# A change to a kernel

A Trainium2 kernel in raw Bass. Each change is traced through the code before it is run; then its result is given, and at the end why.

## The inputs

From the reference program:

~~~python
D_MODEL = 1024
BATCH = 1
SEQ = 512
DEPTH = 2
HEAD_DIM = 64
Q_BLOCK = 128
ROPE_THETA = 10000.0
NORM_EPS = 1e-6
A_HEADS = 4
A_V_DIM = 2 * HEAD_DIM
B_HEADS = 8
B_PATTERNS = ((128, 1), (512, 4), (2048, 16))
C_HEADS = 4
C_NOPE_DIM = 64
C_ROPE_DIM = 32
C_V_DIM = 128
C_Q_RANK = 384
C_KV_RANK = 256
D_HEADS = 4
D_HEAD_DIM = 128
MIX_WIDTH = A_HEADS * A_V_DIM + B_HEADS * HEAD_DIM
EVEN_WIDTHS = (A_HEADS * 2 * HEAD_DIM, A_HEADS * 2 * HEAD_DIM, A_HEADS * A_V_DIM,
               B_HEADS * HEAD_DIM, B_HEADS * HEAD_DIM, B_HEADS * HEAD_DIM)
ODD_WIDTHS = (C_Q_RANK, C_KV_RANK, C_ROPE_DIM,
              D_HEADS * D_HEAD_DIM, D_HEADS * D_HEAD_DIM, D_HEADS * D_HEAD_DIM)
EVEN_IN = 3072
ODD_IN = 2208
D_FF = 2816
CONV_WIDTH = 3
N_EVEN = (DEPTH + 1) // 2
N_ODD = DEPTH // 2
kernel_name = "hybrid_diff_dilated_mla_stickbreak_trunk"
_drawn_inputs = setup_inputs
def setup_inputs(seed: int = 0) -> dict:
    key = jax.random.key(seed)
    ks = iter(jax.random.split(key, 32))
    def dense(shape, fan_in):
        return jax.random.normal(next(ks), shape, jnp.float32) * (fan_in ** -0.5)
    def gain(shape):
        return 1.0 + 0.02 * jax.random.normal(next(ks), shape, jnp.float32)
    def small(shape, std):
        return std * jax.random.normal(next(ks), shape, jnp.float32)
    return {
        "x": jax.random.normal(next(ks), (BATCH, SEQ, D_MODEL), jnp.float32),
        "mix_norm_g": gain((DEPTH, D_MODEL)),
        "ffn_norm_g": gain((DEPTH, D_MODEL)),
        "final_norm_g": gain((D_MODEL,)),
        "ab_w_in": dense((N_EVEN, D_MODEL, EVEN_IN), D_MODEL),
        "a_lambda_q1": small((N_EVEN, HEAD_DIM), 0.1),
        "a_lambda_k1": small((N_EVEN, HEAD_DIM), 0.1),
        "a_lambda_q2": small((N_EVEN, HEAD_DIM), 0.1),
        "a_lambda_k2": small((N_EVEN, HEAD_DIM), 0.1),
        "a_subln_g": gain((N_EVEN, A_V_DIM)),
        "ab_w_out": dense((N_EVEN, MIX_WIDTH, D_MODEL), MIX_WIDTH),
        "cd_w_in": dense((N_ODD, D_MODEL, ODD_IN), D_MODEL),
        "c_q_norm_g": gain((N_ODD, C_Q_RANK)),
        "c_w_uq": dense((N_ODD, C_Q_RANK, C_HEADS * (C_NOPE_DIM + C_ROPE_DIM)), C_Q_RANK),
        "c_kv_norm_g": gain((N_ODD, C_KV_RANK)),
        "c_w_ukv": dense((N_ODD, C_KV_RANK, C_HEADS * (C_NOPE_DIM + C_V_DIM)), C_KV_RANK),
        "cd_w_out": dense((N_ODD, MIX_WIDTH, D_MODEL), MIX_WIDTH),
        "ffn_w_up": dense((DEPTH, D_MODEL, 2 * D_FF), D_MODEL),
        "ffn_conv_w": dense((DEPTH, CONV_WIDTH, D_FF), CONV_WIDTH),
        "ffn_conv_b": small((DEPTH, D_FF), 0.01),
        "ffn_w_down": dense((DEPTH, D_FF, D_MODEL), D_FF),
    }
def setup_inputs(seed=0):
    import zlib
    import numpy as np
    out = dict(_drawn_inputs(seed))
    spreads = {}
    factors = {'ffn_norm_g': 2.963,
     'final_norm_g': 2.995,
     'a_lambda_q1': 8.0,
     'a_subln_g': 4.072,
     'c_q_norm_g': 8.0,
     'c_kv_norm_g': 8.0,
     'ffn_conv_b': 8.0}
    for name, (base, spread) in spreads.items():
        noise = np.random.default_rng([zlib.crc32(name.encode()), seed]).standard_normal(out[name].shape)
        drawn = base * np.exp(spread * noise) if base else spread * noise
        out[name] = __import__('jax').numpy.asarray(drawn.astype(out[name].dtype))
    for name, factor in factors.items():
        out[name] = (out[name] * factor).astype(out[name].dtype)
    return out
~~~

## The kernel

This version passes the check below. Parts that the changes do not touch are left out, as marked.

~~~python
import math
from contextlib import ExitStack
import concourse.bass as bass
from concourse import mybir
SEQ, DM, DFF = 512, 1024, 2816
NT = SEQ // 128
KT = DM // 128
# ... lines 8 to 13 stand in the diff
W_IN0 = 0
W_OUT0 = W_IN0 + 16
W_UP0 = W_OUT0 + 4
W_DN0 = W_UP0 + FT
# ... lines 18 to 20 left out
W_C = W_D23 + 2
W_UQ = W_C + 3
W_UKV = W_UQ + 1
W_OUT1 = W_UKV + 1
W_UP1 = W_OUT1 + 4
W_DN1 = W_UP1 + FT
W_ALL = W_DN1 + FT // 2
C_ID, C_GAIN, C_CMUL, C_COS64, C_SIN64, C_COS32, C_SIN32, C_END = 0, 128, 136, 648, 904, 1160, 1288, 1416
M_CAUSAL, M_STRICT, M_DIL, M_END = 0, 128, 256, 768
V_LAM, V_SUB, V_CONV, V_CG, V_END = 0, 256, 384, 384 + 2 * FT * 4, 384 + 2 * FT * 4 + 5
def trunk_program(nc, x_in, weights, consts, masks, vectors, gains, out):
    f32, f32r, bf16 = mybir.dt.float32, mybir.dt.float32r, mybir.dt.bfloat16
    ACT, ALU, AX = mybir.ActivationFunctionType, mybir.AluOpType, mybir.AxisListType
    ds = bass.ds
    n_tiles = W_ALL
    with ExitStack() as ctx:
        def sb(name, shape, dt=f32):
            return ctx.enter_context(nc.sbuf_tensor(name, shape, dt))
        def sem(name):
            return ctx.enter_context(nc.semaphore(name))
        x = sb("x", [128, NT, DM])
        hT_hi = sb("hT_hi", [128, KT, SEQ], f32r)
# ... lines 43 to 51 stand in the diff
        dk = region[:, 0:2048].rearrange("p (c n) -> p c n", c=4)
        c_tok = region[:, 4096:6784].rearrange("p (t n) -> p t n", t=NT)
# ... lines 54 to 57 left out
        v_tok = region[:, 10368:12416].rearrange("p (t n) -> p t n", t=NT)
        k_tok = region[:, 12416:13952].rearrange("p (t n) -> p t n", t=NT)
# ... lines 60 to 65 stand in the diff
        stage_mem = sb("stage", [128, 1024])
        d_sums = stage_mem[:, :].rearrange("p (a n) -> p a n", a=2)
        mix = stage_mem[:, :].rearrange("p (a n) -> p a n", a=2)
        qk = sb("qk", [128, 4, SEQ])
        def stage_q(t):
# ... lines 71 to 78 stand in the diff
        ident_bf = sb("ident_bf", [128, 128], bf16)
# ... lines 80 to 98 left out
        cos64 = cst[:, C_COS64:C_COS64 + 256].rearrange("p (t d) -> p t d", t=NT)
# ... lines 100 to 111 stand in the diff
        gain_loaded, out_stored = sem("gain_loaded"), sem("out_stored")
        w_loaded = [sem("w_loaded0"), sem("w_loaded1")]
        w_hi_ready, w_lo_ready, mm_done = sem("w_hi_ready"), sem("w_lo_ready"), sem("mm_done")
        first_loaded, warm_ready = sem("first_loaded"), sem("warm_ready")
# ... lines 116 to 120 left out
        x_done = sem("x_done")
        ss_ready, var_ready, sd_ready = sem("ss_ready"), sem("var_ready"), sem("sd_ready")
        src_ready = sem("src_ready")
        turned, turn_hi, turn_lo = sem("turned"), sem("turn_hi"), sem("turn_lo")
        part_low, part_sum = sem("part_low"), sem("part_sum")
        head_high, head_low = sem("head_high"), sem("head_low")
        rope_ready, qk_turned, qT_ready, kT_ready = sem("rope_ready"), sem("qk_turned"), sem("qT_ready"), sem("kT_ready")
        scores_ready, max_ready, exp_ready, mult_ready = sem("scores_ready"), sem("max_ready"), sem("exp_ready"), sem("mult_ready")
        pT_ready, pT_copied, pv_ready, o_ready = sem("pT_ready"), sem("pT_copied"), sem("pv_ready"), sem("o_ready")
# ... lines 130 to 136 stand in the diff
        d_k, latent_sum, dv_copied, c_copied, c_squared, c_turned, c_hi, c_lo, q_scaled, kv_scaled, c_roped = (
            sem(n) for n in ("d_k", "latent_sum", "dv_copied", "c_copied", "c_squared", "c_turned", "c_hi", "c_lo",
# ... lines 139 to 148 left out
            def mark(self, ins):
                ins.then_inc(self.steps, 1)
                self.n += 1
                return self.n
            def wait(self, value):
                self.eng.wait_ge(self.steps, self.shift + value)
            def link(self, ins):
                self.wait(self.mark(ins))
            def loop(self, i, turns, marks):
                start, self.shift = self.n, i * marks
                def end():
                    assert self.n - start == marks, self.n - start
                    self.n, self.shift = start + turns * marks, 0
                return end
        def load_x(eng, t):
            eng.dma_start(x[:, t, :], x_in[0, t * 128:(t + 1) * 128, :]).then_inc(x_loaded[t], 16)
        def norm_base(k):
            return 4 * (k - 1)
        def unit(k):
            return k // 2, k % 2, 128 * (k // 2 + 1)
# ... lines 169 to 174 stand in the diff
                  11: (("q", 3, BOTH),), 12: (("kv", 0, (0,)), ("kv", 1, (0,))), 13: (("kv", 0, (1,)), ("kv", 1, (1,))),
# ... lines 176 to 228 left out
        def _(pool):
# ... lines 230 to 237 left out
            def split_range(a, b):
                b = min(b, n_tiles)
                if a >= b:
                    return
                if a % 2:
                    split_lo(a, 1)
                    a += 1
                if b - a >= 2:
                    with pool.Fori(0, (b - a) // 2) as j:
                        for slot in range(2):
                            split_lo(2 * j + (a + slot), slot)
                if (b - a) % 2:
                    split_lo(b - 1, 0)
# ... lines 251 to 280 left out
            for c in range(0, 1024, LO_COLS):
                cols = slice(c, c + LO_COLS)
                ins = pool.tensor_tensor(w_lo[:, W_OUT0 % 2, cols], w_raw[:, W_OUT0 % 2, cols],
# ... lines 284 to 291 stand in the diff
            pool.wait_ge(c_copied, 8)
# ... lines 293 to 295 left out
            c4, s4 = cos32.unsqueeze(2), sin32.unsqueeze(2)
# ... lines 297 to 311 left out
            ins.then_inc(c_roped, 1)
# ... lines 313 to 319 stand in the diff
            def split_hi(slot, fill, used=UNIT):
                sc.wait_ge(w_loaded[slot], 16 * fill)
                sc.activation(w_hi[:, slot, 0:used], w_raw[:, slot, 0:used], ACT.Copy).then_inc(w_hi_ready, 1)
# ... lines 323 to 328 left out
            def split_after(n):
                if n + 2 < n_tiles:
                    sc.wait_ge(mm_done, 4 * (n + 1))
                    split_hi(n % 2, n // 2 + 2)
            def split_after_in_loop(i, n0):
                sc.wait_ge(mm_done, 8 * i + 4 * (n0 + 1))
                split_hi(n0 % 2, i + (n0 // 2 + 2))
            gains_asked = [0]
            def load_gain():
                g = gains_asked[0]
                sc.dma_start(gain[:, :], gains[:, g, :]).then_inc(gain_loaded, 16)
                gains_asked[0] += 1
# ... lines 341 to 353 left out
            def square(k, t):
                if k == 0:
                    sc.wait_ge(x_loaded[t], 16)
                else:
                    sc.wait_ge(x_done, norm_base(k) + t + 1)
                if t >= 1:
                    sc.wait_ge(ss_ready, 4 * k + t)
# ... lines 361 to 372 stand in the diff
                turns[0] += 1
            def norm(k, n):
# ... lines 375 to 380 left out
                turn_tile(0)
# ... lines 382 to 394 stand in the diff
                              ps[:, bank, :].rearrange("p (j n) -> p j n", j=4), ACT.Copy).then_inc(half_hi, 1)
            def late_half(l):
                n0, place = (W_OUT1, 0) if l else (W_OUT0, 4)
# ... lines 398 to 505 left out
            def attention_c(h, g):
# ... lines 507 to 510 left out
                for k in range(9):
# ... lines 512 to 515 left out
                    if k >= 1:
# ... lines 517 to 545 stand in the diff
                sc.wait_ge(mm_done, 4 * n1)
# ... lines 547 to 615 left out
            sc.preload_act_table_set("sqrt_and_others")
# ... lines 617 to 623 stand in the diff
            sc.preload_act_table_set("natural_log_exp_and_others")
# ... lines 625 to 702 left out
            sc.preload_act_table_set("sqrt_and_others")
# ... lines 704 to 710 stand in the diff
                if t >= 2:
# ... lines 712 to 737 left out
        def _(ve):
# ... lines 739 to 771 left out
            def split_part(m, slot, a, b, last):
                ve.wait_ge(w_hi_ready, m + 1)
                ins = ve.tensor_tensor(w_lo[:, slot, a:b], w_raw[:, slot, a:b], w_hi[:, slot, a:b].bitcast(f32),
# ... lines 775 to 786 stand in the diff
                part = x[:, t, 512:1024]
                ve.tensor_tensor(part, part, ps[:, 4 + t, :], ALU.add).then_inc(x_done, 1)
# ... lines 789 to 797 left out
            def scale_x(k, t, dst):
                if dst is xn and t >= 2:
# ... lines 800 to 808 stand in the diff
                    for t in range(3):
# ... lines 810 to 826 left out
                tile_variance(k, 3)
# ... lines 828 to 834 stand in the diff
# ... lines 835 to 981 left out
            def late_first(n, t):
                ve.wait_ge(mm_done, 4 * n + (1, 2, 3, 6)[t])
# ... lines 984 to 1017 stand in the diff
                    ve.tensor_tensor(hT_lo[:, places, :], act[:, ds(kt, count), :], hT_hi[:, places, :].bitcast(f32),
                                     ALU.subtract).then_inc(act_lo[l], count)
# ... lines 1020 to 1236 left out
        def _(pe):
# ... lines 1238 to 1241 left out
            def turn_tile(t, source, ready, bank=None):
                bank = 2 * t if bank is None else bank
                for j in range(KT):
                    if j % 4 == 0:
                        ready(t, j // 4)
                    ins = pe.transpose(ps[:, bank + j // 4, 128 * (j % 4):128 * (j % 4) + 128], source(t, j), ident)
                    if j % 4 == 3:
                        ins.then_inc(turned, 1)
            def turn(source, ready):
                for t in range(NT):
# ... lines 1252 to 1260 stand in the diff
                for step in ("A0", "A1", "A2", "B0", "B1", "A3", "x0", "B2", "x1", "B3"):
# ... lines 1262 to 1286 left out
                    for k, m in products:
# ... lines 1288 to 1290 left out
                        bank = t + (4 if step[0] == "B" else a_bank)
                        ins = pe.matmul(ps[:, bank, :], h[:, k0 + k, t * 128:(t + 1) * 128],
                                        w[:, slot, k * 512:(k + 1) * 512], start=first and (k, m) == products[0],
                                        stop=(step[0] == "B" or a_bank == 0) and (k, m) == products[-1])
# ... lines 1295 to 1306 stand in the diff
                        products = [(k, m) for m in ((0, 1, 2) if half else (0, 2, 1)) for k in range(KT)]
                    else:
                        products = [(k, m) for k in range(KT) for m in range(3)]
                    for k, m in products:
                        if half == 0 and s == 0 and (k, m) == (0, 1):
                            pe.wait_ge(w_lo_ready, tile + 1)
# ... lines 1313 to 1322 stand in the diff
                        ins.then_inc(mm_done, 2)
                    elif s == 0:
                        turn_xn(2)
                turns[0] += 1
                norms[0] += 1
            def tokens_tile(slot, first, last, k0, nk, width, banks, before=None, offset=0, inc=1):
                for t in range(NT):
                    if before:
                        before(t)
                    for k in range(nk):
                        for n, (h, w) in enumerate(PASSES):
                            ins = pe.matmul(ps[:, banks[t], 0:width], h[:, k0 + k, t * 128:(t + 1) * 128],
                                            w[:, slot, k * width:(k + 1) * width],
# ... lines 1336 to 1345 stand in the diff
                pe.wait_ge(turn_lo, 8 * (turns[0] - 1) + 2 * t + 2)
# ... lines 1347 to 1543 left out
            def attention_c(h, g):
# ... lines 1545 to 1566 left out
                if g == 8:
# ... lines 1568 to 1609 stand in the diff
                                  2 * i + (n1 + b + 2), 8 * i + 4 * (b + 2))
# ... lines 1611 to 1845 left out
def _weight_tiles(ab_w_in, ab_w_out, cd_w_in, c_w_uq, c_w_ukv, cd_w_out, ffn_w_up, ffn_w_down):
    import numpy as np
    def tiles(a):
        a = a.transpose(1, 0, 2).reshape(128, -1)
        out = np.zeros((1, 128, UNIT), np.float32)
        out[0, :, :a.shape[1]] = a
        return out
# ... lines 1853 to 1860 left out
    def output(w, early):
        w = w.reshape(2, 4, 128, 2, 512)
        return [tiles(w[h, :, :, c, :]) for h in (early, 1 - early) for c in range(2)]
# ... lines 1864 to 1871 stand in the diff
# ... lines 1872 to 1914 left out
~~~

## The check

Each version is built for the chip and then run in the instruction-level simulator with its race detector on. The run must end, and the outputs must be finite and agree with the reference within bounds. A version can fail by a data race, a semaphore race, a deadlock, NaN or inf, wrong values, a read of memory that it has not written, or a refusal by the build. The simulator fills memory that was never written with NaN and refuses most reads of bytes that still belong to an earlier tile.

## Change 1, to the kernel above

~~~diff
--- before.py
+++ after.py
@@ -8,6 +8,9 @@
 FT = DFF // 128
 UNIT = 2048
 LO_COLS = 512
+REGION = 17024
+PAIRS = FT // 2
+LAST = PAIRS - 1
 IN_COLS = 4 * 384
 EPS = 1e-6
 LAM_INIT = 0.8 - 0.6 * math.exp(-0.3 * 0)
@@ -43,9 +46,10 @@
         hT_lo = sb("hT_lo", [128, KT, SEQ], f32r)
         w_raw = sb("w_raw", [128, 2, UNIT])
         w_hi = sb("w_hi", [128, 2, UNIT], f32r)
+        w_lo_at = nc.sbuf_base
         w_lo = sb("w_lo", [128, 2, UNIT], f32r)
         region_at = nc.sbuf_base
-        region = sb("region", [128, 17024])
+        region = sb("region", [128, REGION])
         y = region[:, 0:12288].rearrange("p (t n) -> p t n", t=NT)
         act = region[:, 0:FT * SEQ].rearrange("p (j n) -> p j n", j=FT)
         final = region[:, 0:4096].rearrange("p (t n) -> p t n", t=NT)
@@ -60,6 +64,7 @@
         oT_hi, oT_lo = (nc.alloc_sbuf_tensor_at(n, [128, 4, SEQ], f32r, offset=region_at + 4 * at)
                         for n, at in (("oT_hi", 13952), ("oT_lo", 2048)))
         c_tmp = region[:, 16000:17024].rearrange("p (a n) -> p a n", a=2)
+        assert nc.sbuf_base == region_at + 4 * REGION
         xn = sb("xn", [128, 2, DM])
         probs = xn[:, 0, :].rearrange("p (a n) -> p a n", a=2)
         probsT = xn[:, 1, :].rearrange("p (a n) -> p a n", a=2)
@@ -71,8 +76,11 @@
             return qk[:, t, 0:128].rearrange("p (m d) -> p m d", m=2)
         def stage_k(t):
             return qk[:, t, 128:256].rearrange("p (m d) -> p m d", m=2)
+        late_at = nc.sbuf_base - 4 * 2 * SEQ
         tmp = sb("tmp", [128, 2, SEQ])
         gain = sb("gain", [128, DM])
+        cst_at = nc.sbuf_base
+        assert cst_at == late_at + 4 * 3 * DM
         cst = sb("cst", [128, C_END])
         vec = sb("vec", [128, V_END])
         mask_bf = sb("mask_bf", [128, M_END], bf16)
@@ -100,12 +108,29 @@
         sin64 = cst[:, C_SIN64:C_SIN64 + 256].rearrange("p (t d) -> p t d", t=NT)
         cos32 = cst[:, C_COS32:C_COS32 + 128].rearrange("p (t d) -> p t d", t=NT)
         sin32 = cst[:, C_SIN32:C_SIN32 + 128].rearrange("p (t d) -> p t d", t=NT)
-        first_hi = nc.alloc_sbuf_tensor_at("first_hi", [128, 4, SEQ], f32r, offset=region_at + 4 * 12288)
-        first_lo = nc.alloc_sbuf_tensor_at("first_lo", [128, 4, SEQ], f32r, offset=region_at + 4 * (12288 + 4 * SEQ))
         masks_f32 = region[:, 12288:12288 + M_END]
         split_at = region_at + 4 * (12288 + M_END)
         q_split, k_high, k_low = (nc.alloc_sbuf_tensor_at(n, [128, 2, SEQ], f32r, offset=split_at + 4 * 2 * SEQ * j)
                                   for j, n in enumerate(("q_split", "k_high", "k_low")))
+        spare_at = nc.sbuf_base
+        spare = sb("spare", [128, 1536])
+        def at(name, shape, offset, dt=f32r):
+            return nc.alloc_sbuf_tensor_at(name, shape, dt, offset=offset)
+        xn_at, act_end = region_at + 4 * REGION, region_at + 4 * FT * SEQ
+        T_PLACES = ((xn_at, xn_at + 4096), (xn_at + 8192, cst_at + 4 * C_CMUL), (act_end, act_end + 4096))
+        t_hi = [at(f"t_hi{j}", [128, 4, 256], a) for j, (a, b) in enumerate(T_PLACES)]
+        t_lo = [at(f"t_lo{j}", [128, 4, 256], b) for j, (a, b) in enumerate(T_PLACES)]
+        t_raw = [at(f"t_raw{j}", [128, 4, 256], b, f32) for j, (a, b) in enumerate(T_PLACES)]
+        z = region[:, 13312:15104]
+        p1 = (region[:, 15104:15360], vec[:, 0:256])
+        S_PLACES = ((region_at + 4 * 15360, late_at), (late_at + 4 * 1536, spare_at))
+        s_hi = [at(f"s_hi{j}", [128, 1536], a) for j, (a, b) in enumerate(S_PLACES)]
+        s_lo = [at(f"s_lo{j}", [128, 1536], b) for j, (a, b) in enumerate(S_PLACES)]
+        s_raw = [at(f"s_raw{j}", [128, 1536], b, f32) for j, (a, b) in enumerate(S_PLACES)]
+        s1_raw = [at(f"s1_raw{j}", [128, 512], w_lo_at + 4 * (UNIT * j + 1536), f32) for j in range(2)]
+        raw_h = region[:, 14 * SEQ:FT * SEQ].rearrange("p (j n) -> p j n", j=KT)
+        t3_raw = region[:, 12 * SEQ:14 * SEQ].rearrange("p (k n) -> p k n", k=4)
+        z1, z2 = z[:, 512:1024], z[:, 0:512]
         ps = ctx.enter_context(nc.psum_tensor("ps", [128, 8, 512], f32))
         x_loaded = [sem(f"x_loaded{t}") for t in range(NT)]
         ident_loaded, cst_loaded, vec_loaded, mask_loaded = sem("ident_loaded"), sem("cst_loaded"), sem("vec_loaded"), sem("mask_loaded")
@@ -130,7 +155,12 @@
         mix_ready = sem("mix_ready")
         conv_started, conv_done, silu_ready = [[sem(f"{n}{l}") for l in range(2)] for n in
                                                ("conv_started", "conv_done", "silu_ready")]
-        val_bank_free = [sem(f"val_bank_free{l}") for l in range(2)]
+        raw_copied, t_summed, t_high, t_low = [[sem(f"{n}{l}") for l in range(2)] for n in
+                                               ("raw_copied", "t_summed", "t_high", "t_low")]
+        s_summed, s_high, s_low, s4_low = [[sem(f"{n}{l}") for l in range(2)] for n in
+                                           ("s_summed", "s_high", "s_low", "s4_low")]
+        product_done, p1_copied, combined, act_done = [[sem(f"{n}{l}") for l in range(2)] for n in
+                                                       ("product_done", "p1_copied", "combined", "act_done")]
         act_hi, act_lo = [[sem(f"{n}{l}") for l in range(2)] for n in ("act_hi", "act_lo")]
         o_hi = sem("o_hi")
         half_turned, half_hi, half_lo, early_added = sem("half_turned"), sem("half_hi"), sem("half_lo"), sem("early_added")
@@ -169,6 +199,7 @@
         X_STEPS, A_FREE, B_FREE = (4, 5, 7, 8), 6, 8
         FIRST_BANK = (6, 7, 2, 3)
         FIRST_TURN = (0, 2, 4, 0)
+        PLAIN_TURN, MLP_TURN = (0, 2, 4, 6), (0, 2, 4, 0)
         BOTH = (0, 1)
         D_PROJECT = {0: (0, 5), 1: (5, 10), 2: (10, 15), 3: (15, 20), 4: (20, 24), 5: (24, 28), 6: (28, 32)}
         D_FILL = {7: (("q", 0, (0,)),), 8: (("q", 1, (0,)),), 9: (("q", 0, (1,)), ("q", 1, (1,))), 10: (("q", 2, BOTH),),
@@ -284,8 +315,28 @@
                                          w_hi[:, W_OUT0 % 2, cols].bitcast(f32), ALU.subtract)
             ins.then_inc(first_out_low, 1)
             rope_group(7)
+            def low(dst, raw, high):
+                return pool.tensor_tensor(dst, raw, high.bitcast(f32), ALU.subtract)
+            def block_lows(l, n0):
+                with pool.Fori(1, PAIRS) as i:
+                    for half in range(2):
+                        tile = 2 * i + (half - 2)
+                        pool.wait_ge(w_hi_ready, 2 * i + (n0 + half + 1))
+                        for a in (0, 512):
+                            low(w_lo[:, half, a:a + 512], w_raw[:, half, a:a + 512], w_hi[:, half, a:a + 512])
+                        pool.wait_ge(s_summed[l], tile + 1)
+                        low(w_lo[:, half, 1024:1536], w_raw[:, half, 1024:1536], w_hi[:, half, 1024:1536])\
+                          .then_inc(w_lo_ready, 1)
+                        pool.wait_ge(s_high[l], 2 * tile + 1)
+                        low(w_lo[:, half, 1536:UNIT], s1_raw[half][:, :], w_hi[:, half, 1536:UNIT]).then_inc(s_low[l], 1)
+                        pool.wait_ge(s_high[l], 2 * tile + 2)
+                        for a in (0, 512):
+                            low(s_lo[half][:, a:a + 512], s_raw[half][:, a:a + 512], s_hi[half][:, a:a + 512])\
+                              .then_inc(s_low[l], 1)
             pool.wait_ge(w_lo_ready, W_OUT0 + 1)
-            split_range(W_OUT0 + 1, W_C + 2)
+            split_range(W_OUT0 + 1, W_UP0 + 2)
+            block_lows(0, W_UP0)
+            split_range(W_DN0, W_C + 2)
             split_lo(W_C + 2, (W_C + 2) % 2, 1440, 480)
             split_lo(W_UQ, W_UQ % 2, 1152, 384)
             split_lo(W_UKV, W_UKV % 2, 1536)
@@ -313,7 +364,9 @@
             pool.wait_ge(out_low, 3)
             pool.tensor_tensor(w_lo[:, W_OUT1 % 2, 1536:UNIT], w_raw[:, W_OUT1 % 2, 1536:UNIT],
                                w_hi[:, W_OUT1 % 2, 1536:UNIT].bitcast(f32), ALU.subtract).then_inc(w_lo_ready, 1)
-            split_range(W_OUT1 + 1, n_tiles)
+            split_range(W_OUT1 + 1, W_UP1 + 2)
+            block_lows(1, W_UP1)
+            split_range(W_DN1, n_tiles)
         @block.scalar
         def _(sc):
             own = Own(sc, act_own)
@@ -361,12 +414,16 @@
                 sc.activation(tmp[:, :, :].rearrange("p a n -> p (a n)"), x[:, t, :], ACT.Square,
                               accum_out=ss[:, t:t + 1]).then_inc(ss_ready, 1)
             turns = [0]
-            def turn_tile(t):
+            def turn_tile(t, banks=PLAIN_TURN):
                 for g in range(2):
-                    b = 2 * t + g
-                    sc.wait_ge(turned, 8 * turns[0] + b + 1)
+                    sc.wait_ge(turned, 8 * turns[0] + 2 * t + g + 1)
                     sc.activation(hT_hi[:, 4 * g:4 * g + 4, t * 128:(t + 1) * 128],
-                                  ps[:, b, :].rearrange("p (j n) -> p j n", j=4), ACT.Copy).then_inc(turn_hi, 1)
+                                  ps[:, banks[t] + g, :].rearrange("p (j n) -> p j n", j=4), ACT.Copy).then_inc(turn_hi, 1)
+            def copy_raw(l, t):
+                for g in range(2):
+                    sc.activation(raw_h[:, 4 * g:4 * g + 4, t * 128:(t + 1) * 128],
+                                  ps[:, MLP_TURN[t] + g, :].rearrange("p (j n) -> p j n", j=4), ACT.Copy)\
+                      .then_inc(raw_copied[l], 1)
             def turn():
                 for t in range(NT):
                     turn_tile(t)
@@ -382,13 +439,19 @@
                 turn_tile(1)
                 square(k, 2)
                 root(k, 2, eps[:, 0:1])
+                before_mlp = k in (1, 3)
+                if before_mlp:
+                    copy_raw(k // 2, 0)
                 square(k, 3)
                 root(k, 3, eps[:, 0:1])
                 sc.wait_ge(mm_done, 4 * n + B_FREE)
                 split_hi((n + 1) % 2, (n + 1) // 2 + 2)
                 turn_tile(2)
-                turn_tile(3)
+                turn_tile(3, MLP_TURN if before_mlp else PLAIN_TURN)
                 turns[0] += 1
+                if before_mlp:
+                    for t in (2, 1, 3):
+                        copy_raw(k // 2, t)
             def half_high(count, bank, place, t):
                 sc.wait_ge(half_turned, count)
                 sc.activation(hT_hi[:, place:place + 4, t * 128:(t + 1) * 128],
@@ -517,29 +580,65 @@
                         copy_turned(g, k - 1)
             def mlp(l, n0):
                 n1 = n0 + FT
-                def pair(i, before_last_split=None):
-                    for s in range(2):
-                        sc.wait_ge(mm_done, 8 * i + 4 * n0 + 2 * s + 2)
-                        col = V_CONV + l * FT * 4 + 4 * s
-                        sc.activation(qk[:, s, :], ps[:, s, :], ACT.Identity,
-                                      scale=vec[:, ds(8 * i + (col + 2), 1)],
-                                      bias=vec[:, ds(8 * i + (col + 3), 1)]).then_inc(conv_started[l], 1)
-                    split_after_in_loop(i, n0)
+                def gate_start(i, s, source):
+                    col = V_CONV + l * FT * 4 + 4 * s
+                    sc.activation(qk[:, s, :], source, ACT.Identity, scale=vec[:, ds(8 * i + (col + 2), 1)],
+                                  bias=vec[:, ds(8 * i + (col + 3), 1)]).then_inc(conv_started[l], 1)
+                def silu(i):
                     for s in range(2):
                         sc.wait_ge(conv_done[l], 2 * i + s + 1)
-                        sc.activation(qk[:, 2 + s, :], qk[:, s, :], ACT.Silu).then_inc(silu_ready[l], 1)
-                    if before_last_split:
-                        before_last_split()
-                    split_after_in_loop(i, n0 + 1)
-                    sc.wait_ge(silu_ready[l], 2 * i + 2)
+                        sc.activation(qk[:, s, :], qk[:, s, :], ACT.Silu).then_inc(silu_ready[l], 1)
+                def block_high(i, half):
+                    sc.wait_ge(mm_done, 8 * i + 4 * (n0 + half - 1))
+                    sc.wait_ge(w_loaded[half], 16 * i + 16 * (n0 // 2 + 1))
+                    sc.activation(w_hi[:, half, 0:1536], w_raw[:, half, 0:1536], ACT.Copy).then_inc(w_hi_ready, 1)
+                def sum_highs(i, half):
+                    sc.wait_ge(s_summed[l], 2 * i + (half - 1))
+                    sc.activation(w_hi[:, half, 1536:UNIT], s1_raw[half][:, :], ACT.Copy).then_inc(s_high[l], 1)
+                    sc.activation(s_hi[half][:, :], s_raw[half][:, :], ACT.Copy).then_inc(s_high[l], 1)
+                def copy_p1(i, half):
+                    sc.wait_ge(product_done[l], 4 * i + (2 * half - 3))
+                    sc.activation(p1[half], ps[:, 4 * half + 3, 0:256], ACT.Copy).then_inc(p1_copied[l], 1)
                 def first_highs():
-                    sc.wait_ge(val_bank_free[l], 2 + 4)
+                    sc.wait_ge(act_done[l], 2)
+                    sc.wait_ge(product_done[l], 4 * LAST)
                     for u in (0, 2):
-                        sc.activation(first_hi[:, u:u + 2, :], act[:, u:u + 2, :], ACT.Copy).then_inc(act_hi[l], 2)
-                    sc.preload_act_table_set("sqrt_and_others")
-                with sc.Fori(0, FT // 2 - 1) as i:
+                        sc.activation(hT_hi[:, u:u + 2, :], act[:, u:u + 2, :], ACT.Copy).then_inc(act_hi[l], 2)
+                def pair(i, last=False):
+                    block_high(i, 1)
+                    copy_p1(i, 0)
+                    sum_highs(i, 1)
+                    if last:
+                        split_after(n1 - 2)
+                    else:
+                        block_high(i + 1, 0)
+                    copy_p1(i, 1)
+                    if not last:
+                        sum_highs(i + 1, 0)
+                    sc.wait_ge(combined[l], 2 * i + 1)
+                    for s in range(2):
+                        gate_start(i, s, (z1, z2)[s])
+                    silu(i)
+                    if last:
+                        first_highs()
+                        sc.preload_act_table_set("sqrt_and_others")
+                        split_after(n1 - 1)
+                        load_gain()
+                for j, summed in enumerate((1, 3, 4)):
+                    sc.wait_ge(t_summed[l], summed)
+                    sc.activation(t_hi[j][:, :, :], t_raw[j][:, :, :], ACT.Copy).then_inc(t_high[l], 1)
+                for s in range(2):
+                    sc.wait_ge(mm_done, 4 * n0 + 2 * s + 2)
+                    gate_start(0, s, ps[:, 6 + s, :])
+                block_high(1, 0)
+                sum_highs(1, 0)
+                silu(0)
+                sc.wait_ge(t_summed[l], 4)
+                sc.wait_ge(mm_done, 4 * (n0 + 2))
+                sc.activation(hT_hi[:, 0:4, 256:512], t3_raw, ACT.Copy).then_inc(t_high[l], 1)
+                with sc.Fori(1, LAST) as i:
                     pair(i)
-                pair(FT // 2 - 1, first_highs)
+                pair(LAST, last=True)
                 def halves(u0, kt, slot, count=4):
                     sc.activation(hT_hi[:, 4 * slot + u0:4 * slot + u0 + count, :], act[:, ds(kt, count), :], ACT.Copy)\
                       .then_inc(act_hi[l], count)
@@ -617,7 +716,6 @@
             late_half(0)
             norm(1, W_OUT0 + 2)
             sc.preload_act_table_set("silu_and_others")
-            load_gain()
             mlp(0, W_UP0)
             norm(2, W_DQK - 2)
             load_gain()
@@ -704,7 +802,6 @@
             late_half(1)
             norm(3, W_OUT1 + 2)
             sc.preload_act_table_set("silu_and_others")
-            load_gain()
             mlp(1, W_UP1)
             for t in range(NT):
                 sc.wait_ge(front_added, t + 1)
@@ -775,12 +872,12 @@
                                        ALU.subtract)
                 if last:
                     ins.then_inc(w_lo_ready, 1)
-            def lows(b):
+            def lows(b, banks):
                 t, g = b // 2, b % 2
                 ve.wait_ge(turn_hi, 8 * turns[0] + b + 1)
                 hi = hT_hi[:, 4 * g:4 * g + 4, t * 128:(t + 1) * 128]
                 ve.tensor_tensor(hT_lo[:, 4 * g:4 * g + 4, t * 128:(t + 1) * 128],
-                                 ps[:, b, :].rearrange("p (j n) -> p j n", j=4), hi.bitcast(f32),
+                                 ps[:, banks[t] + g, :].rearrange("p (j n) -> p j n", j=4), hi.bitcast(f32),
                                  ALU.subtract).then_inc(turn_lo, 1)
             def add_to_x(n, t):
                 ve.wait_ge(mm_done, 4 * n + X_STEPS[t])
@@ -800,9 +897,9 @@
                     ve.wait_ge(turned, 8 * turns[0] + 2 * (t - 1))
                 ve.scalar_tensor_tensor(xn[:, t % 2, :] if dst is xn else dst[:, t, :], x[:, t, :],
                                         rstd[:, t:t + 1], gain[:, :], ALU.mult, ALU.mult).then_inc(src_ready, 1)
-            def tile_lows(t):
-                lows(2 * t)
-                lows(2 * t + 1)
+            def tile_lows(t, banks=PLAIN_TURN):
+                lows(2 * t, banks)
+                lows(2 * t + 1, banks)
             def norm(k, n):
                 after_output = k in (1, 3)
                 if after_output:
@@ -828,7 +925,7 @@
                 own.link(rsqrt(3))
                 scale_x(k, 3, xn)
                 tile_lows(2)
-                tile_lows(3)
+                tile_lows(3, MLP_TURN if after_output else PLAIN_TURN)
                 turns[0] += 1
             def head_lows(g, heads=(0, 1), between=None):
                 for m in heads:
@@ -984,34 +1081,102 @@
                 part = x[:, t, 0:512]
                 ve.tensor_tensor(part, part, ps[:, t, :], ALU.add)
             def mlp(l, n0):
-                ve.sem_inc(val_bank_free[l], 2)
+                ve.sem_inc(combined[l], 1)
                 n1 = n0 + FT
-                def pair(i, before_values=None):
+                def convolve(i, sources):
                     for s in range(2):
                         col = V_CONV + l * FT * 4 + 4 * s
                         ve.wait_ge(conv_started[l], 2 * i + s + 1)
-                        own.link(ve.scalar_tensor_tensor(qk[:, s, 1:SEQ], ps[:, s, 0:SEQ - 1],
+                        own.link(ve.scalar_tensor_tensor(qk[:, s, 1:SEQ], sources[s][:, 0:SEQ - 1],
                                                          vec[:, ds(8 * i + (col + 1), 1)], qk[:, s, 1:SEQ],
                                                          ALU.mult, ALU.add))
-                        ve.scalar_tensor_tensor(qk[:, s, 2:SEQ], ps[:, s, 0:SEQ - 2], vec[:, ds(8 * i + col, 1)],
+                        ve.scalar_tensor_tensor(qk[:, s, 2:SEQ], sources[s][:, 0:SEQ - 2], vec[:, ds(8 * i + col, 1)],
                                                 qk[:, s, 2:SEQ], ALU.mult, ALU.add).then_inc(conv_done[l], 1)
-                    if before_values:
-                        before_values()
+                def block_sums(i, half):
+                    a11, a12, a22, a21 = (w_raw[:, half, 512 * j:512 * j + 512] for j in range(4))
+                    s1, (s2, s3, s4) = s1_raw[half][:, :], (s_raw[half][:, 512 * j:512 * j + 512] for j in range(3))
+                    ve.wait_ge(mm_done, 8 * i + 4 * (n0 + half - 1))
+                    ve.wait_ge(w_loaded[half], 16 * i + 16 * (n0 // 2 + 1))
+                    first = own.mark(ve.tensor_tensor(s1, a21, a22, ALU.add))
+                    ve.tensor_tensor(s3, a11, a21, ALU.subtract)
+                    own.wait(first)
+                    own.link(ve.tensor_tensor(s2, s1, a11, ALU.subtract))
+                    ve.tensor_tensor(s4, a12, s2, ALU.subtract).then_inc(s_summed[l], 1)
+                def fourth_low(i, half):
+                    ve.wait_ge(s_high[l], 4 * i + (2 * half - 2))
+                    ve.tensor_tensor(s_lo[half][:, 1024:1536], s_raw[half][:, 1024:1536],
+                                     s_hi[half][:, 1024:1536].bitcast(f32), ALU.subtract).then_inc(s4_low[l], 1)
+                def two(bank):
+                    return ps[:, bank, :].rearrange("p (a n) -> p a n", a=2)
+                def combine_block(i, half, last=False):
+                    b = 4 * half
+                    if not last:
+                        ve.wait_ge(product_done[l], 4 * i + (2 * half - 2))
+                    else:
+                        ve.wait_ge(mm_done, 4 * n1)
+                    ve.wait_ge(p1_copied[l], 2 * i + (half - 1))
+                    own.link(ve.tensor_tensor(z[:, 512:1536].rearrange("p (a n) -> p a n", a=2)[:, :, 0:256], two(b),
+                                              p1[half].unsqueeze(1).broadcast_to([128, 2, 256]), ALU.add))
+                    ve.wait_ge(mm_done, 8 * i + 4 * (n0 + half + 1))
+                    u34 = z[:, 1280:1792].rearrange("p (a n) -> p a n", a=2)
+                    own.link(ve.tensor_tensor(u34, two(b + 1),
+                                              z[:, 1024:1280].unsqueeze(1).broadcast_to([128, 2, 256]), ALU.add))
+                    ve.tensor_tensor(z[:, 0:1536].rearrange("p (a n) -> p a n", a=2)[:, :, 0:256], two(b + 2), u34, ALU.add)
+                    ve.tensor_tensor(z[:, 256:512], ps[:, b + 1, 256:512], z[:, 1280:1536], ALU.add)\
+                      .then_inc(combined[l], 1)
+                def multiply(i):
+                    ve.wait_ge(combined[l], 2 * i + 2)
                     for s in range(2):
                         ve.wait_ge(silu_ready[l], 2 * i + s + 1)
-                        ve.wait_ge(mm_done, 8 * i + 4 * (n0 + 1) + 2 * s + 2)
-                        ve.tensor_tensor(act[:, ds(2 * i + s, 1), :], ps[:, 2 + s:3 + s, :], qk[:, 2 + s:3 + s, :],
-                                         ALU.mult).then_inc(val_bank_free[l], 1)
+                        ve.tensor_tensor(act[:, ds(2 * i + s, 1), :], (z1, z2)[s].unsqueeze(1), qk[:, s:s + 1, :],
+                                         ALU.mult).then_inc(act_done[l], 1)
                 def first_lows():
                     for u in (0, 2):
                         ve.wait_ge(act_hi[l], u + 2)
-                        ve.tensor_tensor(first_lo[:, u:u + 2, :], act[:, u:u + 2, :], first_hi[:, u:u + 2, :].bitcast(f32),
+                        ve.tensor_tensor(hT_lo[:, u:u + 2, :], act[:, u:u + 2, :], hT_hi[:, u:u + 2, :].bitcast(f32),
                                          ALU.subtract).then_inc(act_lo[l], 2)
-                with ve.Fori(0, FT // 2 - 1) as i:
-                    end = own.loop(i, FT // 2 - 1, 2)
+                def pair(i, last=False):
+                    block_sums(i, 1)
+                    fourth_low(i, 1)
+                    if not last:
+                        block_sums(i + 1, 0)
+                    combine_block(i, 0)
+                    if not last:
+                        fourth_low(i + 1, 0)
+                    convolve(i, (z1, z2))
+                    if last:
+                        first_lows()
+                    combine_block(i, 1, last)
+                    multiply(i)
+                ve.wait_ge(raw_copied[l], 8)
+                b11, b12, b21, b22 = (raw_h[:, 4 * k:4 * k + 4, 256 * t:256 * t + 256] for k in range(2) for t in range(2))
+                first = own.mark(ve.tensor_tensor(t_raw[0][:, :, :], b12, b11, ALU.subtract))
+                own.wait(first)
+                ve.sem_inc(t_summed[l], 1)
+                ve.tensor_tensor(t3_raw, b22, b12, ALU.subtract).then_inc(t_summed[l], 1)
+                own.link(ve.tensor_tensor(t_raw[1][:, :, :], b22, t_raw[0][:, :, :], ALU.subtract))
+                ve.sem_inc(t_summed[l], 1)
+                ve.tensor_tensor(t_raw[2][:, :, :], b21, t_raw[1][:, :, :], ALU.subtract).then_inc(t_summed[l], 1)
+                for j in range(3):
+                    ve.wait_ge(t_high[l], j + 1)
+                    ve.tensor_tensor(t_lo[j][:, :, :], t_raw[j][:, :, :], t_hi[j][:, :, :].bitcast(f32), ALU.subtract)\
+                      .then_inc(t_low[l], 1)
+                convolve(0, (ps[:, 6, :], ps[:, 7, :]))
+                block_sums(1, 0)
+                fourth_low(1, 0)
+                for s in range(2):
+                    ve.wait_ge(silu_ready[l], s + 1)
+                    ve.wait_ge(mm_done, 4 * (n0 + 1) + 2 * s + 2)
+                    ins = ve.tensor_tensor(act[:, s:s + 1, :], ps[:, 4 + s:5 + s, :], qk[:, s:s + 1, :], ALU.mult)
+                ins.then_inc(combined[l], 1)
+                ve.wait_ge(t_high[l], 4)
+                ve.tensor_tensor(hT_lo[:, 0:4, 256:512], t3_raw, hT_hi[:, 0:4, 256:512].bitcast(f32), ALU.subtract)\
+                  .then_inc(t_low[l], 1)
+                with ve.Fori(1, LAST) as i:
+                    end = own.loop(i - 1, LAST - 1, 10)
                     pair(i)
                     end()
-                pair(FT // 2 - 1, first_lows)
+                pair(LAST, last=True)
                 def lows_of(done, u0, kt, slot, count=4):
                     ve.wait_ge(act_hi[l], done)
                     places = slice(4 * slot + u0, 4 * slot + u0 + count)
@@ -1252,9 +1417,13 @@
                     turn_tile(t, source, ready)
                 turns[0] += 1
             norms = [0]
-            def turn_xn(t):
+            def turn_xn(t, bank=None):
                 turn_tile(t, lambda t, j: xn[:, t % 2, j * 128:(j + 1) * 128],
-                          lambda t, g: pe.wait_ge(src_ready, src_base() + t + 1) if g == 0 else None)
+                          lambda t, g: pe.wait_ge(src_ready, src_base() + t + 1) if g == 0 else None, bank)
+            def in_tile(blocked, k, s):
+                if not blocked:
+                    return 256 * k + 128 * s
+                return 128 * k if s == 0 else 1024 + 128 * ((k + 4) % KT)
             def src_base():
                 return 4 * norms[0]
             def last_two(n, a_part, b_part, b_ready=None, a_bank=4, a_ready=None):
@@ -1295,12 +1464,14 @@
                     ins.then_inc(mm_done, 1)
             def final_norm():
                 return norms[0] == 4
-            def first_tile(tile):
-                slot = tile % 2
+            def first_tile(tile, l=None):
+                slot, blocked, bank = tile % 2, l is not None, 0 if l is None else 6
                 pe.wait_ge(w_hi_ready, tile + 1)
                 for half, s in ((0, 0), (0, 1), (1, 0), (1, 1)):
                     if half == 0:
                         pe.wait_ge(turn_lo, 8 * turns[0] + 4)
+                        if blocked:
+                            pe.wait_ge(x_done, norm_base(norms[0]) + 3 + s)
                     else:
                         pe.wait_ge(turn_hi, 8 * turns[0] + 8)
                     if s == 0:
@@ -1313,10 +1484,12 @@
                         if half and s == 0 and (k, m) == (0, 2):
                             pe.wait_ge(turn_lo, 8 * turns[0] + 8)
                         if half == 0 and s == 1 and (k, m) == (4, 0):
-                            turn_xn(3)
+                            if blocked:
+                                pe.wait_ge(raw_copied[l], 2)
+                            turn_xn(3, MLP_TURN[3] if blocked else None)
                         h, w = PASSES[m]
-                        ins = pe.matmul(ps[:, s, 256 * half:256 * half + 256],
-                                        w[:, slot, k * 256 + 128 * s:k * 256 + 128 * s + 128],
+                        col = in_tile(blocked, k, s)
+                        ins = pe.matmul(ps[:, bank + s, 256 * half:256 * half + 256], w[:, slot, col:col + 128],
                                         h[:, k, 256 * half:256 * half + 256],
                                         start=(k, m) == products[0], stop=(k, m) == products[-1])
                     if half:
@@ -1336,10 +1509,11 @@
                                             start=first and k == 0 and n == 0,
                                             stop=last and k == nk - 1 and n == 2)
                     ins.then_inc(mm_done, inc)
-            def channels(slot, s, bank, pitch=256):
+            def channels(slot, s, bank, blocked=False):
                 for k in range(KT):
+                    col = in_tile(blocked, k, s)
                     for n, (h, w) in enumerate(PASSES):
-                        ins = pe.matmul(bank, w[:, slot, k * pitch + 128 * s:k * pitch + 128 * s + 128], h[:, k:k + 1, :],
+                        ins = pe.matmul(bank, w[:, slot, col:col + 128], h[:, k:k + 1, :],
                                         start=k == 0 and n == 0, stop=k == KT - 1 and n == 2)
                 ins.then_inc(mm_done, 2)
             def tok_ready(t):
@@ -1568,42 +1742,75 @@
                     early_product(1, W_OUT1, 4, 4, 2)
                     turn_heads(9, 1)
             def mlp(l, n0):
-                def pair(i, first=False):
-                    for half in range(2):
-                        if first and half == 0:
-                            first_tile(n0)
-                            continue
-                        pe.wait_ge(w_lo_ready, 2 * i + (n0 + half + 1))
-                        for s in range(2):
-                            if half:
-                                pe.wait_ge(val_bank_free[l], 2 * i + s + 1)
-                            channels(half, s, ps[:, 2 * half + s:2 * half + s + 1, :])
-                    pe.wait_ge(conv_done[l], 2 * i + 2)
-                pair(0, first=True)
-                with pe.Fori(1, FT // 2) as i:
-                    pair(i)
                 n1 = n0 + FT
-                def down_tile(slot, parts, last, wait_w, wait_lo, beside=False):
+                def weights_of(half, name):
+                    if name in ("A11", "A12", "A22", "S1"):
+                        j = ("A11", "A12", "A22", "S1").index(name)
+                        return tuple(w[:, half, 512 * j:512 * j + 512] for w in (w_hi, w_lo))
+                    j = ("S2", "S3", "S4").index(name)
+                    return tuple(w[half][:, 512 * j:512 * j + 512] for w in (s_hi, s_lo))
+                def moving(name):
+                    if name in ("T1", "T2", "T4"):
+                        j = ("T1", "T2", "T4").index(name)
+                        return t_hi[j][:, :, :], t_lo[j][:, :, :]
+                    k, t = {"B11": (0, 0), "T3": (0, 256), "B21": (4, 0), "B22": (4, 256)}[name]
+                    return tuple(h[:, k:k + 4, t:t + 256] for h in (hT_hi, hT_lo))
+                PARTS = {1: ("A11", "B11", 3, 0), 2: ("A12", "B21", 0, 0), 3: ("S4", "B22", 2, 256),
+                         4: ("A22", "T4", 2, 0), 5: ("S1", "T1", 1, 256), 6: ("S2", "T2", 0, 256), 7: ("S3", "T3", 1, 0)}
+                def product(half, p):
+                    left, right, bank, col = PARTS[p]
+                    (wh, wl), (th, tl) = weights_of(half, left), moving(right)
+                    for k in range(4):
+                        for n, (w, t) in enumerate(((wh, th), (wh, tl), (wl, th))):
+                            ins = pe.matmul(ps[:, 4 * half + bank, col:col + 256], w[:, 128 * k:128 * k + 128], t[:, k, :],
+                                            start=k == 0 and n == 0, stop=k == 3 and n == 2)
+                    return ins
+                def block_tile(i, half, first=False, last=False):
+                    pe.wait_ge(combined[l], 2 * i + (half - 1))
+                    pe.wait_ge(w_lo_ready, 2 * i + (n0 + half + 1))
+                    product(half, 1).then_inc(product_done[l], 1)
+                    product(half, 2)
+                    for p in (7, 3, 5, 6, 4) if last else (3, 5, 6, 4, 7):
+                        if p == 3:
+                            pe.wait_ge(s4_low[l], 2 * i + (half - 1))
+                        elif p in (5, 6, 7):
+                            pe.wait_ge(s_low[l], 6 * i + 3 * (half - 2) + (p - 4))
+                        if first and p != 3:
+                            pe.wait_ge(t_low[l], {5: 1, 6: 2, 4: 3, 7: 4}[p])
+                        ins = product(half, p)
+                        if p == (7 if last else 6):
+                            ins.then_inc(product_done[l], 1)
+                    ins.then_inc(mm_done, 4)
+                first_tile(n0, l)
+                pe.wait_ge(w_lo_ready, n0 + 2)
+                pe.wait_ge(raw_copied[l], 4)
+                for s in range(2):
+                    channels(1, s, ps[:, 4 + s:5 + s, :], True)
+                pe.wait_ge(raw_copied[l], 8)
+                block_tile(1, 0, first=True)
+                block_tile(1, 1)
+                with pe.Fori(2, LAST) as i:
+                    block_tile(i, 0)
+                    block_tile(i, 1)
+                block_tile(LAST, 0)
+                block_tile(LAST, 1, last=True)
+                def down_tile(slot, parts, last, wait_w, wait_lo):
                     pe.wait_ge(w_lo_ready, wait_w)
                     pe.wait_ge(act_lo[l], wait_lo)
                     for c, units, first, stop, incs in parts:
                         for t in range(NT):
-                            if beside and t == 2:
-                                pe.wait_ge(val_bank_free[l], 2 + FT)
                             for u in units:
                                 for n, (h, w) in enumerate(PASSES):
-                                    if beside:
-                                        a = first_lo[:, u, :] if n == 2 else first_hi[:, u, :]
-                                    else:
-                                        a = h[:, 4 * slot + u, :]
-                                    ins = pe.matmul(ps[:, 4 * c + t, :], a[:, t * 128:(t + 1) * 128],
+                                    ins = pe.matmul(ps[:, 4 * c + t, :], h[:, 4 * slot + u, t * 128:(t + 1) * 128],
                                                     w[:, slot, u * 512:(u + 1) * 512],
                                                     start=first and u == units[0] and n == 0,
                                                     stop=stop and u == units[-1] and n == 2)
                             if incs[t]:
                                 ins.then_inc(mm_done, incs[t])
                 every, four = (1, 1, 1, 1), (0, 1, 2, 3)
-                down_tile(0, [(0, four, True, False, every)], False, n1 + 1, 4, beside=True)
+                pe.wait_ge(combined[l], 2 * LAST + 1)
+                down_tile(0, [(0, four, True, False, every)], False, n1 + 1, 4)
+                pe.wait_ge(combined[l], 2 * LAST + 2)
                 with pe.Fori(0, 2) as i:
                     for b in range(2):
                         down_tile(1 - b, [(0, four, False, False, every)], False,
@@ -1864,8 +2071,12 @@
     def channels(w, width=256):
         w = w.reshape(KT, 128, -1)
         return [tiles(w[:, :, c:c + width]) for c in range(0, w.shape[2], width)]
+    def blocks(w):
+        w = w.reshape(KT, 128, -1)
+        return [tiles(np.concatenate([w[a:a + 4, :, c + f:c + f + 128] for f, a in ((0, 0), (0, 4), (128, 4), (128, 0))]))
+                for c in range(0, w.shape[2], 256)]
     def mlp(l):
-        gate, val = channels(ffn_w_up[l][:, :DFF]), channels(ffn_w_up[l][:, DFF:])
+        gate, val = blocks(ffn_w_up[l][:, :DFF]), blocks(ffn_w_up[l][:, DFF:])
         up = [t for pair in zip(gate, val) for t in pair]
         units = [ffn_w_down[l].reshape(FT, 128, DM)[k, :, 512 * c:512 * c + 512] for c in range(2) for k in range(FT)]
         return up + [tiles(np.stack(units[u:u + 4])) for u in range(0, 2 * FT, 4)]
~~~

### Trace

1. Hunks in order.
- Constants `REGION`, `PAIRS=11`, `LAST=10`.
- New aliases by offset: `t_hi/t_lo/t_raw`, `s_hi/s_lo/s_raw`, `s1_raw`, `raw_h`, `t3_raw`, `z`, `p1`. New tensor `spare`, 6 KiB per partition. `first_hi/first_lo` and `val_bank_free` are removed.
- About a dozen semaphore pairs are added.
- Pool gains `block_lows`.
- Scalar: `turn_tile` takes banks, and `copy_raw` and a new `mlp` appear. `load_gain` moves into the last pair.
- Vector: `block_sums`, `fourth_low`, `combine_block`, `multiply`.
- PE: a Strassen-Winograd `block_tile`, and `first_tile` on banks 6 and 7.
- Host: `blocks` lays gate and value tiles out as A11, A12, A22, A21.

2. Algebra. Blocks are f halves by K halves. `for f, a in ((0,0),(0,4),(128,4),(128,0))` gives A11, A12, A22, A21 at columns 0, 512, 1024, 1536. S1=A21+A22, S2=S1−A11, S3=A11−A21, S4=A12−S2. T1=B12−B11, T3=B22−B12, T2=B22−T1, T4=B21−T2 (sign-flipped). The generator order is `for k in range(2) for t in range(2)`: b11, b12, b21, b22. Winograd has U2=P1+P6, U3=U2+P7, U4=U2+P5, C11=P1+P2, C12=U4+P3, C21=U3−P4 with T4=T2−B21, so +P4 here, and C22=U3+P5. The signs fit.

3. PSUM places: bank0 = P2 | P6, bank1 = P7 | P5, bank2 = P4 | P3, bank3 = P1. `combine_block` first writes a-stride 512 from z[512]: z[512:768]=P2+P1=C11, z[1024:1280]=P6+P1=U2. Then u34 is z[1280:1536]=P7+U2=U3 and z[1536:1792]=P5+U2=U4. The third write goes to z[0:256]=P4+U3=C21 and z[768:1024]: its view `z[:,0:1536]` with a=2 has pitch 768, so z[768:1024]=P3+U4=C12. z[256:512]=P5+U3=C22. z1=z[512:1024] holds C11|C12, z2 holds C21|C22. Correct. z has 1792 columns, 13312 to 15104; the last column used is 1791.

4. Does one bank see two open groups? P6 starts in bank 0 after P2 stopped, and clearing bits leaves data. Groups run sequentially, so the partial sums hold.

5. Memory. Region ends at 17024. act is 22·512=11264, and act_end holds t_hi[2] and t_lo[2] at 11264..13312. z is 13312..15104, p1[0] 15104..15360, s_hi[0] from 15360 for 1536 = 16896. These fit. raw_h is 14·512=7168..11264, i.e. act units 14 to 21; t3_raw is 6144..7168, units 12 and 13. act unit 12 is first written in pair 6, long after. xn at region end is 2048 columns, 8192 bytes: t_hi[0] and t_lo[0] fill it, and t_hi[1] goes to xn_at+8192, the tensor after xn, `stage` (4096 bytes). Lines between 60 and 65 may hold the declarations; the diff shows `probsT` directly before `stage`. t_lo[1] sits at cst column 136, C_CMUL, 1024 columns to 1160; COS32 starts at 1160. It overwrites C_CMUL, COS64 and SIN64 in mlp 0.

6. Are COS64, SIN64 and C_CMUL read after mlp 0? Layer 1 uses cos32 at 1160. CMUL could belong to the dilated attention of layer 0 (head group B). The names suggest so; the reading lines are left out. p1[1] is vec[:,0:256], V_LAM, the lambda of the even layer, likewise used once. With DEPTH 2 there is one even layer.

7. late_at = base after qk − 4·1024, which is the last two qk rows, qk[:,2:4]. The assert `cst_at == late_at + 4*3*DM` gives 1024 qk, 1024 tmp, 1024 gain. s_hi[0] is 15360 in region; s_lo[0]=late_at, 1536 columns: qk[2:4] and tmp[0]. s_hi[1] is late_at+4·1536: tmp[1] and gain. s_lo[1] is spare. SiLU is now in place in qk[:,0:2], so qk rows 2 and 3 are free. tmp is written by `square`, before; gain is read by `scale_x`, before mlp. The next gain load must follow the last read of s_hi[1]: `load_gain()` comes after `split_after(n1-1)`, which waits `mm_done` 4·n1, met only when the last `block_tile` finishes. That closes the gain question.

8. w_lo slot columns 1536..2048 hold s1_raw, then w_lo for S1. `block_sums(i,half)` writes s1_raw after `mm_done` ≥ 8i+4(n0+half−1): for (1,0), 4·n0+4, tile n0 done, whose slot is 0 when n0 is even. W_UP0=20 is even; W_UP1 parity must be even as the previous code used slot `half`. Done tile n0 used all of w_lo slot 0, so the write is ordered. The Pool low for S1 reads s1_raw and writes the same bytes in place, after `s_high` 2·tile+1, tile 0 for (1,0). Vector S2 reads s1_raw, but `s_summed` comes after S4, which follows S2. In order.

9. w_raw reload: who refills slot while A21 and A11 are still being read by Vector? The load issuer (SP lines left out) waits on the lo count. The last Pool `w_lo_ready` for a tile comes after `s_summed[l] ≥ tile+1`, so S sums have read w_raw before it. That covers A21.

10. `w_hi_ready` counts: `block_high` one each. In Pool, tile for i=1, half=0 waits 2+n0+1=n0+3: the third tile's high. Right. `w_loaded` waits 16·i+16(n0/2+1): i=1 gives fill n0/2+2 loads, tile n0+2 in slot 0 is load number n0/2+2. Right. LAST: `block_high(LAST,1)` is the last up tile, index n0+21. `split_after(n1-2)` then waits mm_done 4(n1−1) and splits tile n1. Good; `block_lows` covers i 1..10 = 20 tiles, n0+2..n0+21.

11. `combined` counts: `sem_inc` 1, then the first multiply +1 → 2. Then each combine +1. `block_tile(1,0)` waits 2+0−1=1: banks 0..3, met at once. `block_tile(1,1)` waits 2: banks 4..7 freed after the tile-0 values were multiplied and conv 0 read banks 6, 7. `block_tile(2,0)` waits 3: after combine (1,0). gate_start waits 2i+1: i=1 → 3. multiply waits 2i+2=4. Right. z reuse: combine(i,1) writes z1 while gate_start reads it on Scalar? In Vector order, `convolve` waits both `conv_started`, so both gate reads are done; convolve's own z reads precede on the same engine. The `own.link` waits in `convolve` and `combine_block` cover this vector write-after-read. The next combine (i+1,0) follows `multiply`, which reads z, and the `own` waits of `block_sums` lie between.

12. Scalar gate_start (i=2) writes qk[:,0] while multiply(1) reads it? It waits `combined` 5, incremented by combine(2,0), after multiply(1) in Vector order. Vector completion in order; closed. p1[0] reuse: copy_p1(2,0) waits product_done 4·2−3=5: product 1 of block (2,0), which followed `combined` 3, set after z reads p1. Closed.

13. `product_done` counts: two per tile. combine(1,0) waits 4+0−2=2, combine(1,1) 4: P1 and P6 done. But which products are finished? P2 and P6 in bank 0, P1 in bank 3. Order 3,5,6: P6 increments, then 4 (bank 2) and 7 (bank 1) run while Vector reads bank 0. No conflict. Scalar copy_p1 reads bank 3 while PE writes bank 0. Good. In the last tile order is 7,3,5,6,4 and 7 increments; combine waits `mm_done` 4·n1. `first_highs` waits product_done 4·LAST=40: tiles 20×2=40, the last at P7 of (10,1).

14. Does `first_highs` overwrite hT_hi[:,0:4] while later products read B11, B22, T3? act units 0..3 go to hT places 0..3: B11 (P1) and T3 (P7) lie there; P7 last done is 40th. B21, B22 are places 4..7. P1, P2 and P7 precede. Fine, hence the reordering. The Vector `first_lows` writes hT_lo 0..3 after. Then later `halves` fill places 4..7 after more waits (lines left out), but pair's split_after(n1-1) on Scalar waits 4·n1 beforehand.

15. Deadlock in the last pair? Scalar: `silu(10)` waits conv_done, then first_highs waits `act_done` 2 and P7. Vector: convolve, then `first_lows` waits act_hi, then combine(10,1). PE last tile waits `combined` 2·10+0=20, from combine(9,1); count: 2+2·9=20. Its s_low waits come from earlier steps. No cycle. `act_done` counts multiply(1) onward, 2 after pair 1; units 0, 1 came earlier in the queue, and units 2, 3 are those of pair 1. Fine.

16. S slot reuse: block_sums(i+1,0) writes s_raw[0] (=s_lo[0]) after mm_done for tile (i,0): 8(i+1)+4(n0−1)=4(n0+2i+1). Tile (i,0) is index n0+2i. Good. Sum_highs writes s_hi after s_summed, later. s_lo[0] overlaps tmp: `square` precedes mlp. s_raw[0] columns 0..1023 are qk[2:4]. Pool's low waits `s_high`. `s_low` waits: 6i+3(half−2)+(p−4): i=1, half 0 → p5:1, p6:2, p7:3. Right. `s4_low`: waits 2i+half−1=1. Right. `fourth_low` waits s_high 4i+2half−2=2 ✓.

17. Own marks: in the loop, each trip has block_sums 2 marks ×2 =4, combine 2×2=4, convolve 2: total 10. ✓ `own.loop(i-1, LAST-1, 10)` ✓.

18. First tile: banks 6, 7. `turn_xn(3, 0)` writes banks 0,1 after `raw_copied` 2, and vector's lows of tile 0 by turn_lo+4. Banks 4/5 for channels wait raw_copied 4 (t=0, t=2). Banks 2,3 used by block_tile wait 8. Lows of t=2 done by turn_lo 8. Banks 6, 7 wait `x_done` +3, +4, the add_to_x of tiles 2 and 3. ✓ Deadlock: PE needs raw_copied 2 before turning xn 3; Scalar copy_raw(0) comes after root(2), before split_hi, no dependence on PE later than A/B steps. ✓

19. T sources overwritten: t_raw[0] is in xn second half, t_hi[0] in xn first; raw_copied 8 implies the transposes of all tiles finished. t3 hi overwrites hT_hi[0:4,256:512] (B12), still read by tiles n0, n0+1: waits mm_done 4(n0+2) ✓; the low follows t_high 4. t_hi[1] at stage: free then. Vector T2 reads t_raw[0] while t_lo[0] is written in place only later; T4 reads t_raw[1] before. Scalar j waits 1, 3, 4: increments by `sem_inc` after `own.wait(first)` =1; t3 =2; T2 3; T4 4. Can `sem_inc` 3 be met out of order? link orders it. ✓ raw_h overlaps t_raw[2]? 11264 onward, disjoint.

20. act unit 14 onward overwrites raw_h in pair 7, much later. `y` and masks in region are attention-phase. cst alias for layer 1 repeats harmlessly.

21. Forecast: the riskiest new access is reusing hT places 0..3 under the last tile, closed by `sc.wait_ge(product_done[l], 4 * LAST)` and the 7-first order. The float error of Winograd with three-pass splitting stays near fp32. Left-out readers of CMUL and stage remain. The printed counts agree, so a pass is expected.

Verdict before the run: it passes the check (chance of passing: 77 in 100).

### Result

The version failed with a data race.

~~~text
PsumBankConflict: PSUM bank conflict (core 0): Activation READ(ps) and the earlier DVE READ(ps) both use PSUM bank 0, partitions 0-31, and nothing orders them: the earlier instruction is DVE instruction #402 and engine Activation is only synchronized with DVE instructions through #401.
Prior Instruction I-2749 : DVE TensorTensor wait:S[turn_hi]>=9 out=[dt.float32r@hT_lo_set:[[4096, 128], [512, 4], [1, 128]]] in=[dt.float32@ps_set:[[4096, 128], [1, 512]], dt.float32@hT_hi_set:[[4096, 128], [512, 4], [1, 128]]] op=AluOpType.subtract  update:S[turn_lo]++1
Current Instruction I-1104 : ACT Activation out=[dt.float32@region_set+7168:[[17024, 128], [512, 4], [1, 128]]] in=[dt.float32@ps_set:[[4096, 128], [1, 512]], 0, 1, 0] func=ActivationFunctionType.Copy  update:S[raw_copied0]++1
~~~

## Trying a fix

Activation I-1104 is `copy_raw(0, 0)`: its output starts at region column 7168, the start of `raw_h`. DVE I-2749, #402, is `lows` of tile 0: `turn_hi`>=9 is 8*1+0+1. The Scalar copy in `turn_tile` releases that subtraction, and the added `copy_raw` reads bank 0 again after `root(k, 2, ...)` with no wait on it. Activation is synchronized only through #401. The Trainium skill's PSUM page says that even two reads of one bank and quadrant by these engines collide. Each raw copy therefore needs the `turn_lo` count of its own half: 8*turns+2t+g+1. Tiles 2, 1 and 3 have the same gap. Waiting inside `copy_raw` covers all four tiles and keeps both readers. The last three calls must precede `turns[0] += 1`, or they would wait for a later norm.

~~~diff
--- before.py
+++ after.py
@@ -422,4 +422,5 @@
             def copy_raw(l, t):
                 for g in range(2):
+                    sc.wait_ge(turn_lo, 8 * turns[0] + 2 * t + g + 1)
                     sc.activation(raw_h[:, 4 * g:4 * g + 4, t * 128:(t + 1) * 128],
                                   ps[:, MLP_TURN[t] + g, :].rearrange("p (j n) -> p j n", j=4), ACT.Copy)\
@@ -449,8 +450,8 @@
                 turn_tile(2)
                 turn_tile(3, MLP_TURN if before_mlp else PLAIN_TURN)
-                turns[0] += 1
                 if before_mlp:
                     for t in (2, 1, 3):
                         copy_raw(k // 2, t)
+                turns[0] += 1
             def half_high(count, bank, place, t):
                 sc.wait_ge(half_turned, count)
~~~

Each raw copy now follows the low subtraction on its bank; for norm 1 the counts are 9 and 10, then 13 and 14, 11 and 12, 15 and 16. The new risk is a cycle at tile 0, but #402 comes directly after #401, which `square(k, 2)` has likely already awaited, so it should not need the later `square(k, 3)`. The other three copies follow all turns. A hidden second fault in the many new memory aliases or left-out readers weighs more. Chance of passing: 69 in 100.

The patched version passed the check.

The run confirms that the patched kernel builds and passes; the patched version was not run on a chip. This is a cure: it gives up the overlap of the raw copies of tiles 0, 2 and 3 with the low subtractions of their own halves. "Tiles 2, 1 and 3 have the same gap" is false for tile 1, which was already ordered through PE. Neither hunk was run alone. The `square(k, 2)` argument in the forecast remains a guess about left-out lines.

## Why change 1 failed

The deciding rule is in the Trainium skill on PSUM: a ScalarE read that overlaps a VectorE read on one bank and quadrant raises `PSUM_COLLISION`, and the readers mostly get wrong data. A chip would be harmed whenever the two overlap.

Before the change, ScalarE read each of these turned banks once, and VectorE's `turn_hi` wait ordered the pair.

Tile 1's raw copy kept an indirect order. It follows `turn_tile(3, ...)`, whose `turned` wait needs transposes that PE issues in `first_tile` after waiting on `turn_lo` at `8 * turns[0] + 4`.

The trace in hindsight. Step 18 went wrong. It weighed the banks of `MLP_TURN` only against later PE writes ("`turn_xn(3, 0)` writes banks 0,1 after `raw_copied` 2, and vector's lows of tile 0 by turn_lo+4") and checked `copy_raw(0)` only for deadlock. It never paired the ScalarE and VectorE reads of one bank, as if two reads could not conflict. Step 13 did compare engines by bank, but only in `block_tile`.

The printed code showed it: the body of `copy_raw` contains no wait, and `lows` reads `ps[:, banks[t] + g, :]` after `turn_hi`. In `norm` the calls for tiles 2, 1 and 3 follow `turn_tile(3, ...)` directly. For tiles 2 and 3, no line between the `turn_hi` increments and the copies waits on the `turn_lo` counts of these tiles, directly or through PE.

The patched version passed without touching the z columns, the `combined` and `product_done` counts or the ten marks per trip of steps 3, 11, 13 and 17.

To carry over. When a change adds another ScalarE read of a PSUM bank that VectorE also reads, look for an order between the two reads, made by a direct wait or by a chain of waits through another engine. On one bank and quadrant, read against read conflicts, and a wait that orders VectorE's read after an earlier ScalarE read does not order it against one added after the increment waited for.
